# Whole decode-step trunk in split float32r: projections, windowed attention, short convolution, chunk MLP and merge, with side work interleaved on a virtual clock

A Trainium2 kernel in Tile, reviewed for correctness before it was run.

## The reference

~~~python
import jax, jax.numpy as jnp
from jax import lax
import numpy as np
D_MODEL = 1024
BATCH = 1
SEQ = 2048
DEPTH = 1
DEC_BATCH = 8
DEC_SEQ = 8
PAST_LEN = 2048
PAGE_SIZE = 128
N_HEADS = 8
N_KV_HEADS = 2
HEAD_DIM = 64
Q_GROUP = N_HEADS // N_KV_HEADS
ATTN_WIDTH = N_HEADS * HEAD_DIM
KV_WIDTH = N_KV_HEADS * HEAD_DIM
WINDOW = 128
CONV_WIDTH = D_MODEL // 2
CONV_K = 3
CHUNK = 128
MLP_WIDTH = D_MODEL // 2
N_SPATIAL_GROUPS = 4
SPATIAL_GROUP_DIM = MLP_WIDTH // N_SPATIAL_GROUPS
N_BRANCHES = 3
EPS = 1e-6
NEG_INF = -1e30
COL_SIZES = (ATTN_WIDTH, KV_WIDTH, KV_WIDTH, ATTN_WIDTH,
             CONV_WIDTH, CONV_WIDTH, CONV_WIDTH, CONV_WIDTH,
             MLP_WIDTH, MLP_WIDTH, MLP_WIDTH,
             N_BRANCHES * D_MODEL)
IN_COLS = sum(COL_SIZES)
kernel_name = "hybrid_swa_shortconv_chunkmlp_decode_step"
def _rmsnorm(x, w):
    xf = x.astype(jnp.float32)
    r = lax.rsqrt(jnp.mean(xf * xf, axis=-1, keepdims=True) + EPS)
    return (xf * r).astype(x.dtype) * w
def _alibi_slopes():
    h = jnp.arange(1, N_HEADS + 1, dtype=jnp.float32)
    return jnp.exp2(-8.0 * h / N_HEADS).reshape(N_KV_HEADS, Q_GROUP)
def _split_cols(h):
    parts = []
    start = 0
    for size in COL_SIZES:
        parts.append(h[..., start:start + size])
        start += size
    return parts
def _mixer_inputs(x, p):
    n, t = x.shape[0], x.shape[1]
    xn = _rmsnorm(x, p["norm_w"])
    h = jnp.einsum("btd,de->bte", xn, p["w_in"])
    q, k, v, z_a, gate_b, gate_c, h_b, z_b, u, v_c, z_c, g = _split_cols(h)
    q = _rmsnorm(q.reshape(n, t, N_KV_HEADS, Q_GROUP, HEAD_DIM), p["q_norm_w"])
    k = _rmsnorm(k.reshape(n, t, N_KV_HEADS, HEAD_DIM), p["k_norm_w"])
    v = v.reshape(n, t, N_KV_HEADS, HEAD_DIM)
    conv_in = gate_c * h_b
    v_c = _rmsnorm(v_c, p["v_norm_w"])
    gates = jax.nn.sigmoid(g + p["b_gate"]).reshape(n, t, N_BRANCHES, D_MODEL)
    return q, k, v, z_a, gate_b, conv_in, z_b, u, v_c, z_c, gates
def _sink_attend(q, k, v, dist, valid, sinks):
    s = jnp.einsum("...qkgd,...skd->...kgqs", q, k).astype(jnp.float32) * (HEAD_DIM ** -0.5)
    s = s - _alibi_slopes()[:, :, None, None] * dist.astype(jnp.float32)
    s = jnp.where(valid, s, NEG_INF)
    sink = sinks.astype(jnp.float32).reshape(N_KV_HEADS, Q_GROUP, 1, 1)
    mx = jnp.maximum(s.max(axis=-1, keepdims=True), sink)
    e = jnp.exp(s - mx)
    prob = e / (e.sum(axis=-1, keepdims=True) + jnp.exp(sink - mx))
    return jnp.einsum("...kgqs,...skd->...qkgd", prob.astype(v.dtype), v)
def _attn_prompt(q, k, v, sinks):
    b, s = q.shape[0], q.shape[1]
    nb = s // WINDOW
    qb = q.reshape(b, nb, WINDOW, N_KV_HEADS, Q_GROUP, HEAD_DIM)
    kb = k.reshape(b, nb, WINDOW, N_KV_HEADS, HEAD_DIM)
    vb = v.reshape(b, nb, WINDOW, N_KV_HEADS, HEAD_DIM)
    def with_prev(t):
        prev = jnp.concatenate([jnp.zeros_like(t[:, :1]), t[:, :-1]], axis=1)
        return jnp.concatenate([prev, t], axis=2)
    kk, vv = with_prev(kb), with_prev(vb)
    i = jnp.arange(WINDOW)[:, None]
    j = jnp.arange(2 * WINDOW)[None, :]
    dist = i + WINDOW - j
    band = (dist >= 0) & (dist < WINDOW)
    has_prev = (jnp.arange(nb)[:, None, None] > 0) | (j[None] >= WINDOW)
    valid = (band[None] & has_prev)[:, None, None]
    out = _sink_attend(qb, kk, vv, dist, valid, sinks)
    return out.reshape(b, s, ATTN_WIDTH)
def _attn_sample(q, k, v, cache_k, cache_v, sinks):
    n, t = q.shape[0], q.shape[1]
    w = cache_k.shape[1]
    kk = jnp.concatenate([cache_k, k], axis=1)
    vv = jnp.concatenate([cache_v, v], axis=1)
    i = jnp.arange(t)[:, None]
    j = jnp.arange(w + t)[None, :]
    dist = i + w - j
    valid = (dist >= 0) & (dist < WINDOW)
    out = _sink_attend(q, kk, vv, dist, valid, sinks)
    return out.reshape(n, t, ATTN_WIDTH), kk[:, -w:], vv[:, -w:]
def _causal_conv(prev, xc, w):
    t = xc.shape[1]
    xp = jnp.concatenate([prev, xc], axis=1)
    out = w[0] * xp[:, 0:t]
    for r in range(1, CONV_K):
        out = out + w[r] * xp[:, r:r + t]
    return out, xp[:, t:]
def _spatial_gate(u, v_c, w_s, b_s):
    n, t = u.shape[0], u.shape[1]
    length = min(t, CHUNK)
    nc = t // length
    mask = jnp.tril(jnp.ones((length, length), dtype=bool))
    wm = jnp.where(mask, w_s[:, :length, :length], 0.0)
    vb = v_c.reshape(n, nc, length, N_SPATIAL_GROUPS, SPATIAL_GROUP_DIM)
    sp = jnp.einsum("gts,bnsgc->bntgc", wm, vb) + b_s[:, :length].T[:, :, None]
    return u * sp.reshape(n, t, MLP_WIDTH)
def _merge(x, y_a, y_b, y_c, z_a, z_b, z_c, gates, p):
    a = jnp.einsum("bte,ed->btd", jax.nn.silu(z_a) * y_a, p["w_out_a"])
    b = jnp.einsum("bte,ed->btd", jax.nn.silu(z_b) * y_b, p["w_out_b"])
    c = jnp.einsum("bte,ed->btd", jax.nn.silu(z_c) * y_c, p["w_out_c"])
    m = gates[:, :, 0] * a + gates[:, :, 1] * b + gates[:, :, 2] * c
    return x + jnp.einsum("btd,de->bte", m, p["w_o"])
def setup_inputs(seed: int = 0) -> dict:
    key = jax.random.key(seed)
    ks = jax.random.split(key, 24)
    f32 = jnp.float32
    w_buf = min(WINDOW, PAST_LEN)
    def nrm(k, shape, scale):
        return jax.random.normal(k, shape, f32) * scale
    return {
        "x_prompt": nrm(ks[0], (BATCH, SEQ, D_MODEL), 1.0),
        "x_sample": nrm(ks[1], (DEC_BATCH, DEC_SEQ, D_MODEL), 1.0),
        "cache_k": nrm(ks[2], (DEPTH, DEC_BATCH, w_buf, N_KV_HEADS, HEAD_DIM), 1.0),
        "cache_v": nrm(ks[3], (DEPTH, DEC_BATCH, w_buf, N_KV_HEADS, HEAD_DIM), 1.0),
        "state_conv": nrm(ks[4], (DEPTH, DEC_BATCH, CONV_K - 1, CONV_WIDTH), 1.0),
        "norm_w": 1.0 + nrm(ks[5], (DEPTH, D_MODEL), 0.02),
        "w_in": nrm(ks[6], (DEPTH, D_MODEL, IN_COLS), D_MODEL ** -0.5),
        "b_gate": nrm(ks[7], (DEPTH, N_BRANCHES * D_MODEL), 0.02),
        "q_norm_w": 1.0 + nrm(ks[8], (DEPTH, HEAD_DIM), 0.02),
        "k_norm_w": 1.0 + nrm(ks[9], (DEPTH, HEAD_DIM), 0.02),
        "sinks": nrm(ks[10], (DEPTH, N_HEADS), 0.5),
        "conv_w": nrm(ks[11], (DEPTH, CONV_K, CONV_WIDTH), CONV_K ** -0.5),
        "v_norm_w": 1.0 + nrm(ks[12], (DEPTH, MLP_WIDTH), 0.02),
        "w_spatial": nrm(ks[13], (DEPTH, N_SPATIAL_GROUPS, CHUNK, CHUNK), CHUNK ** -0.5),
        "b_spatial": 1.0 + nrm(ks[14], (DEPTH, N_SPATIAL_GROUPS, CHUNK), 0.1),
        "w_out_a": nrm(ks[15], (DEPTH, ATTN_WIDTH, D_MODEL), ATTN_WIDTH ** -0.5),
        "w_out_b": nrm(ks[16], (DEPTH, CONV_WIDTH, D_MODEL), CONV_WIDTH ** -0.5),
        "w_out_c": nrm(ks[17], (DEPTH, MLP_WIDTH, D_MODEL), MLP_WIDTH ** -0.5),
        "w_o": nrm(ks[18], (DEPTH, D_MODEL, D_MODEL), D_MODEL ** -0.5),
    }
def reference(x_prompt, x_sample, cache_k, cache_v, state_conv, norm_w, w_in, b_gate,
              q_norm_w, k_norm_w, sinks, conv_w, v_norm_w, w_spatial, b_spatial,
              w_out_a, w_out_b, w_out_c, w_o):
    yp, ys = x_prompt, x_sample
    pk, pv, pc, sk, sv, sc, scv = [], [], [], [], [], [], []
    for l in range(DEPTH):
        p = {"norm_w": norm_w[l], "w_in": w_in[l], "b_gate": b_gate[l],
             "q_norm_w": q_norm_w[l], "k_norm_w": k_norm_w[l], "v_norm_w": v_norm_w[l],
             "w_out_a": w_out_a[l], "w_out_b": w_out_b[l], "w_out_c": w_out_c[l], "w_o": w_o[l]}
        q, k, v, z_a, gate_b, conv_in, z_b, u, v_c, z_c, gates = _mixer_inputs(yp, p)
        y_a = _attn_prompt(q, k, v, sinks[l])
        conv_out, conv_last = _causal_conv(
            jnp.zeros((yp.shape[0], CONV_K - 1, CONV_WIDTH), yp.dtype), conv_in, conv_w[l])
        y_c = _spatial_gate(u, v_c, w_spatial[l], b_spatial[l])
        w_p = min(WINDOW, yp.shape[1])
        pk.append(k[:, -w_p:])
        pv.append(v[:, -w_p:])
        pc.append(conv_last)
        yp = _merge(yp, y_a, gate_b * conv_out, y_c, z_a, z_b, z_c, gates, p)
        q, k, v, z_a, gate_b, conv_in, z_b, u, v_c, z_c, gates = _mixer_inputs(ys, p)
        y_a, new_k, new_v = _attn_sample(q, k, v, cache_k[l], cache_v[l], sinks[l])
        conv_out, conv_last = _causal_conv(state_conv[l], conv_in, conv_w[l])
        y_c = _spatial_gate(u, v_c, w_spatial[l], b_spatial[l])
        sk.append(new_k)
        sv.append(new_v)
        sc.append(conv_last)
        scv.append(v_c)
        ys = _merge(ys, y_a, gate_b * conv_out, y_c, z_a, z_b, z_c, gates, p)
    return (yp, ys, jnp.stack(pk), jnp.stack(pv), jnp.stack(pc),
            jnp.stack(sk), jnp.stack(sv), jnp.stack(sc), jnp.stack(scv))
_drawn_inputs = setup_inputs
def setup_inputs(seed=0):
    import zlib
    import numpy as np
    out = dict(_drawn_inputs(seed))
    spreads = {}
    factors = {'b_gate': 8.0, 'q_norm_w': 36.944, 'sinks': 33.808, 'v_norm_w': 8.33}
    for name, (base, spread) in spreads.items():
        noise = np.random.default_rng([zlib.crc32(name.encode()), seed]).standard_normal(out[name].shape)
        drawn = base * np.exp(spread * noise) if base else spread * noise
        out[name] = __import__('jax').numpy.asarray(drawn.astype(out[name].dtype))
    for name, factor in factors.items():
        out[name] = (out[name] * factor).astype(out[name].dtype)
    return out
~~~

## The kernel

A first version; none has passed the check yet.

The kernel computes the prompt and sample paths in four blocks of 512 or 576 tokens. Weights are streamed and split into high and low float32r parts, so that three fast matmuls stand in for one fp32 product. A virtual clock (`later`, `tick`, `flush`) places attention, spatial-gate and next-block normalisation pieces between the large GEMMs, which keeps the tensor engine fed. SBUF is shared by tags across phases, and PE and SP follow the order of the code while Tile schedules the other engines.

~~~python
import heapq
from contextlib import ExitStack
import numpy as np
import concourse.bass as bass
import concourse.tile as tile
from concourse import mybir
from concourse._compat import with_exitstack
F32 = mybir.dt.float32
F32R = mybir.dt.float32r
AF = mybir.ActivationFunctionType
ALU = mybir.AluOpType
AX = mybir.AxisListType
P = 128
D = 1024
SEQ = 2048
NS, TS = 8, 8
NTS = NS * TS
NT = SEQ + NTS
HD = 64
EPS = 1e-6
KT = D // P
SLOPES = [2.0 ** -(h + 1) for h in range(8)]
TMAX = 576
WE = 1024
RAWS = 3
AHEAD = 2
UNIT_EVERY = 2.0
AT_QUERIES, AT_SCORES, AT_PROBS, PROBS_EVERY, AT_VALUES = 0.25, 1.75, 3.5, 0.5, 5.25
FIRST_UNIT = 0.75
AT_SPATIAL, SPATIAL_EVERY, SPATIAL_AFTER = 2.0, 0.3, 0.35
NEG = -1e30
SBS = [
    (0, 4, [(0, 512)], False),
    (4, 4, [(0, 512)], False),
    (8, 4, [(0, 512)], False),
    (12, 4, [(0, 288), (288, 576)], True),
]
@with_exitstack
def trunk_kernel(ctx: ExitStack, tc: tile.TileContext, A, O):
    nc = tc.nc
    consts = ctx.enter_context(tc.tile_pool(name="consts", bufs=1))
    res = ctx.enter_context(tc.tile_pool(name="res", bufs=1))
    wts = ctx.enter_context(tc.tile_pool(name="wts", bufs=4))
    raws = ctx.enter_context(tc.tile_pool(name="raws", bufs=RAWS))
    tmps = ctx.enter_context(tc.tile_pool(name="tmps", bufs=5))
    small = ctx.enter_context(tc.tile_pool(name="small", bufs=4))
    psum = ctx.enter_context(tc.tile_pool(name="psum", bufs=1, space=bass.MemoryType.PSUM))
    def ps_mm():
        return psum.tile([P, 512], F32, tag="mm", name="ps_mm", bufs=3)
    def ps_tp():
        return psum.tile([P, 512], F32, tag="tp", name="ps_tp", bufs=2)
    def tmp(name, shape, tag="tmp", bufs=5):
        n = int(np.prod(shape[1:]))
        assert n <= 580
        t = tmps.tile([P, 580], F32, tag=tag, name=name, bufs=bufs)[:, :n]
        if len(shape) == 3:
            t = t.rearrange("p (a b) -> p a b", a=shape[1])
        elif len(shape) == 4:
            t = t.rearrange("p (a b c) -> p a b c", a=shape[1], b=shape[2])
        return t
    def side(name, shape):
        return tmp(name, shape, "side", 2)
    clock = [0.0]
    pending, pieces = [], []
    def later(delay, fn):
        heapq.heappush(pending, (clock[0] + delay, len(pieces)))
        pieces.append(fn)
    def tick(d):
        clock[0] += d
        while pending and pending[0][0] <= clock[0] + 1e-6:
            pieces[heapq.heappop(pending)[1]]()
    def flush():
        while pending:
            pieces[heapq.heappop(pending)[1]]()
    def order():
        for _ in SBS:
            for j in range(6):
                yield "wn", j
            for j in range(28):
                yield "wt", j
            for j in range(6, 10):
                yield "wn", j
            for j in range(24):
                yield "wt", 28 + j
                yield "wout", j
            for j in range(KT):
                yield "wo", j
    units = [(n, j, A[n][j]) for n, j in order()]
    loaded, ready, taken = [], [], [0]
    ahead = dict(loads=0, splits=0)
    def load_to(j):
        while len(loaded) < min(j, len(units)):
            src = units[len(loaded)][2]
            raw = raws.tile([P, WE], F32, tag="raw", name="raw")
            nc.sync.dma_start(raw[:, : src.shape[1]], src)
            loaded.append(raw)
    def split_to(j):
        while len(ready) < min(j, len(units)):
            i = len(ready)
            load_to(i + 1)
            n = units[i][2].shape[1]
            wh = wts.tile([P, WE], F32R, tag="wh", name="wh")
            wl = wts.tile([P, WE], F32R, tag="wl", name="wl")
            split(wh[:, :n], wl[:, :n], loaded[i][:, :n])
            loaded[i] = None
            ready.append((wh, wl))
            load_to(i + 1 + ahead["loads"])
    def take(name, j):
        i = taken[0]
        assert units[i][:2] == (name, j), (units[i][:2], name, j)
        taken[0] += 1
        split_to(i + 1 + ahead["splits"])
        w = ready[i]
        ready[i] = None
        return w
    def const(name):
        src = A[name]
        t = consts.tile(list(src.shape), F32, name="c_" + name)
        nc.sync.dma_start(t, src)
        return t
    mhalf = consts.tile([P, 8], F32, name="mhalf")
    nc.gpsimd.memset(mhalf, -0.5)
    xh = res.tile([P, KT, TMAX], F32R, name="xh")
    xl = res.tile([P, KT, TMAX], F32R, name="xl")
    kst = res.tile([P, 2, 5, P], F32R, name="kst")
    vst = res.tile([P, 5 * 256 + 128], F32R, name="vst")
    hist = consts.tile([P, 4, 2], F32, name="hist")
    consts.tile([P, 48], F32, name="pad")
    nc.vector.memset(hist, 0.0)
    def rstd(out, ssq, n, width):
        nc.gpsimd.tensor_scalar(out, ssq, 1.0 / width, EPS, ALU.mult, ALU.add)
        nc.gpsimd.tensor_tensor(out, out, mhalf[: out.shape[0], :n], ALU.pow)
    def split(hi, lo, src):
        nc.scalar.copy(hi, src)
        nc.vector.tensor_tensor(lo, src, hi.bitcast(F32), ALU.subtract)
    def gemm_t(ps, w, kts, rh, rl, c0, c1):
        wh, wl = w
        o = ps[:, : c1 - c0]
        for k in range(kts):
            ws = slice(k * P, (k + 1) * P)
            nc.tensor.matmul(o, wh[:, ws], rh(k, c0, c1), start=k == 0, stop=False)
            nc.tensor.matmul(o, wh[:, ws], rl(k, c0, c1), start=False, stop=False)
            nc.tensor.matmul(o, wl[:, ws], rh(k, c0, c1), start=False, stop=k == kts - 1)
            if k % 2:
                tick((c1 - c0) / 512 * 0.25)
    xr = (lambda k, a, b: xh[:, k, a:b], lambda k, a, b: xl[:, k, a:b])
    def t_tiles(j, chunks):
        w = take("wt", j)
        for c0, c1 in chunks:
            ps = ps_mm()
            gemm_t(ps, w, KT, *xr, c0, c1)
            yield ps[:, : c1 - c0], c0, c1
    def xrstd(sb):
        t0, _, chunks, _ = SBS[sb]
        n = chunks[-1][1]
        tiles = [(c, min(c + P, n)) for c in range(0, n, P)]
        st = {"x": res.tile([P, 4 * TMAX], F32, tag="za", name="xbuf")}
        st["r"] = res.tile([P, TMAX], F32, tag="acc", name="acc")[:, :n]
        r = small.tile([P, 8], F32, tag="xr", name="xr")
        def piece(j, c0, c1):
            w = c1 - c0
            x = st["x"][:w, j % 2 * D:(j % 2 + 1) * D]
            nc.sync.dma_start(x, A["xn"][t0 * P + c0:t0 * P + c1])
            nc.scalar.activation(x, x, AF.Square, accum_out=r[:w, j:j + 1])
        def fin():
            for j0, j1, w in ((0, n // P, P), (n // P, len(tiles), n % P)):
                if w and j1 > j0:
                    rstd(r[:w, j0:j1], r[:w, j0:j1], j1 - j0, D)
        def spread():
            for t in (tiles[:4], tiles[4:]):
                if t:
                    ps = ps_tp()
                    b = t[0][0]
                    for c0, c1 in t:
                        w = c1 - c0
                        nc.tensor.transpose(
                            ps[:, c0 - b:c1 - b], r[:w, c0 // P:c0 // P + 1].broadcast_to([w, P]), ident[:w, :w]
                        )
                    nc.scalar.copy(st["r"][:, b:t[-1][1]], ps[:, : t[-1][1] - b])
        return st, [lambda j=j, c=c: piece(j, *c) for j, c in enumerate(tiles)] + [fin, spread]
    def xsplit(sb, st):
        t0, _, chunks, _ = SBS[sb]
        n = chunks[-1][1]
        def load(k):
            st[k] = st["x"][:, k % 4 * TMAX:k % 4 * TMAX + n]
            nc.sync.dma_start(st[k], A["xt"][k, :, t0 * P:t0 * P + n])
        def piece(k):
            if not k:
                for j in range(4):
                    load(j)
            x = st[k]
            nc.vector.scalar_tensor_tensor(x, x, nw[:, k:k + 1], st["r"], ALU.mult, ALU.mult)
            split(xh[:, k, :n], xl[:, k, :n], x)
            if k < 4:
                load(k + 4)
        return [lambda k=k: piece(k) for k in range(KT)]
    def first_block():
        xin = res.tile([P, 8 * TMAX], F32, tag="mh", name="xin")
        xnat = res.tile([P, 8 * TMAX], F32, tag="ml", name="xnat")
        r = small.tile([P, 8], F32, tag="xr", name="xr")
        rbuf = res.tile([P, 4 * TMAX], F32, tag="za", name="xrbuf")
        view = lambda t, i: t[:, i * D:(i + 1) * D].rearrange("p (k t) -> p k t", k=KT)
        def load(i, natural):
            if natural:
                nc.sync.dma_start(xnat[:, i * D:(i + 1) * D], A["xn"][i * P:(i + 1) * P])
            else:
                nc.sync.dma_start(view(xin, i), A["xt"][:, :, i * P:(i + 1) * P].rearrange("k p t -> p k t"))
        def piece(i):
            sq, x = xnat[:, i * D:(i + 1) * D], view(xin, i)
            nc.scalar.activation(sq, sq, AF.Square, accum_out=r[:, i:i + 1])
            rstd(r[:, i:i + 1], r[:, i:i + 1], 1, D)
            ps = ps_tp()
            nc.tensor.transpose(ps[:, 0:P], r[:, i:i + 1].broadcast_to([P, P]), ident)
            ts = slice(i * P, (i + 1) * P)
            rb = rbuf[:, ts]
            nc.scalar.copy(rb, ps[:, 0:P])
            for k in range(KT):
                nc.vector.scalar_tensor_tensor(x[:, k], x[:, k], nw[:, k:k + 1], rb, ALU.mult, ALU.mult)
                split(xh[:, k, ts], xl[:, k, ts], x[:, k])
            if i == 3:
                ahead.update(loads=RAWS, splits=AHEAD)
        return load, piece
    def natural(o, i, rows, units, n=256):
        ts = slice(i * P, i * P + rows)
        for k in range(KT):
            wh, wl = units[k // 4]
            ws = slice((k % 4) * n, (k % 4 + 1) * n)
            nc.tensor.matmul(o, xh[:, k, ts], wh[:, ws], start=k == 0, stop=False)
            nc.tensor.matmul(o, xh[:, k, ts], wl[:, ws], start=False, stop=False)
            nc.tensor.matmul(o, xl[:, k, ts], wh[:, ws], start=False, stop=k == KT - 1)
            if k % 4 == 3:
                tick(0.25)
        return o
    def nunits(chunk):
        return [take("wn", 2 * chunk + j) for j in range(2)]
    def wide_outs(n, sample):
        outs = [ps_mm()[:, :] for _ in range(n + sample - 3)]
        outs += [psum.tile([P, 512], F32, tag=t, name="wide" + t, bufs=1)[:, :] for t in ("S0", "S1", "pv")]
        return [(o[:NTS] if i == n else o[:, :], NTS if i == n else P) for i, o in enumerate(outs)]
    def wide(j0, outs):
        for u in range(4):
            wh, wl = take("wn", j0 + u)
            for i, (o, rows) in enumerate(outs):
                ts = slice(i * P, i * P + rows)
                for kk in range(2):
                    k = 2 * u + kk
                    ws = slice(kk * 512, (kk + 1) * 512)
                    nc.tensor.matmul(o, xh[:, k, ts], wh[:, ws], start=k == 0, stop=False)
                    nc.tensor.matmul(o, xh[:, k, ts], wl[:, ws], start=False, stop=False)
                    nc.tensor.matmul(o, xl[:, k, ts], wh[:, ws], start=False, stop=k == KT - 1)
                tick(0.25)
                if u == 3:
                    yield i, o, rows
    def head_rstd(src, rows, nh, tag):
        sq = side("sq", [P, nh * HD])
        nc.scalar.activation(sq[:rows], src, AF.Square)
        s = small.tile([P, nh], F32, tag=tag + "s", name=tag + "s")
        nc.vector.tensor_reduce(s[:rows], sq[:rows].rearrange("p (h d) -> p h d", d=HD), AX.X, ALU.add)
        r = small.tile([P, nh], F32, tag=tag + "r", name=tag + "r")
        rstd(r[:rows], s[:rows], nh, HD)
        return r
    def kv_phase(sb, prepare):
        t0, ntile, _, sample = SBS[sb]
        if sb:
            nc.vector.tensor_copy(kst[:, :, 0, :], kst[:, :, 4, :].bitcast(F32))
            nc.vector.tensor_copy(vst[:, 0:256], vst[:, 1024:1280].bitcast(F32))
        w = nunits(0)
        abuf = res.tile([P, 4 * TMAX], F32, tag="br2h", name="abuf")
        samp = {"abuf": abuf}
        knw = abuf[:, 1024:1152]
        if sample:
            nc.sync.dma_start(knw, A["knw"])
        def keys(i, rows, kd):
            ps = ps_tp()
            for g in range(2):
                nc.tensor.transpose(
                    ps[:, g * rows:(g + 1) * rows], kd[:rows, g].rearrange("p a d -> p (a d)"), ident[:rows, :rows]
                )
            pv = ps[:, : 2 * rows].rearrange("p (g t) -> p g t", g=2)
            if i == ntile:
                kts = abuf[:, 1152:1152 + NTS]
                for g in range(2):
                    hs = slice(g * HD, (g + 1) * HD)
                    nc.scalar.activation(kts[hs], pv[hs, g], AF.Copy, scale=knw2[hs])
                samp["kts"] = kts
                return
            kk = kst[:, :, i + 1, :]
            nc.scalar.activation(kk, pv, AF.Copy, scale=knw2)
            nc.vector.scalar_tensor_tensor(kk[HD:], pv[HD:], knw2[HD:], kk[HD:].bitcast(F32), ALU.mult, ALU.subtract)
        for i in range(ntile + sample):
            rows = NTS if i == ntile else P
            if prepare and i + 1 < ntile:
                later(0.25, lambda i=i: prepare(i + 1))
            o = natural(ps_mm()[:rows, :256], i, rows, w)
            r = head_rstd(o[:, 0:128], rows, 2, "k")
            kd = tmp("kd", [P, 2, 2, HD])
            nc.vector.tensor_tensor(
                kd[:rows],
                o[:, 0:128].rearrange("p (g d) -> p g d", d=HD).unsqueeze(2).broadcast_to([rows, 2, 2, HD]),
                r[:rows].unsqueeze(2).unsqueeze(3).broadcast_to([rows, 2, 2, HD]),
                ALU.mult,
            )
            last = i == ntile
            if last or t0 + i == SEQ // P - 1:
                kvo = tmp("kvo", [P, 2, 2, HD])
                nc.vector.tensor_tensor(
                    kvo[:rows, 0], kd[:rows, :, 0, :], knw[:rows].rearrange("p (g d) -> p g d", d=HD), ALU.mult
                )
                nc.scalar.copy(kvo[:rows, 1], o[:, 128:256].rearrange("p (g d) -> p g d", d=HD))
                if last:
                    for nm, j in (("sk", 0), ("sv", 1)):
                        nc.sync.dma_start(O[nm][:, P - TS:, :], kvo[:rows, j].rearrange("p g d -> p (g d)"))
                else:
                    nc.sync.dma_start(O["pk"], kvo[:, 0].rearrange("p g d -> p (g d)"))
                    nc.sync.dma_start(O["pv"], kvo[:, 1].rearrange("p g d -> p (g d)"))
            if last:
                vs = abuf[:NTS, 1280:1408]
                nc.scalar.copy(vs, o[:, 128:256])
                samp["vs"] = vs
            else:
                b = (i + 1) * 256
                vhi = vst[:, b:b + 384].rearrange("p (g c) -> p g c", g=2)[:, :, 0:HD]
                vps = o[:, 128:256].rearrange("p (g d) -> p g d", d=HD)
                nc.scalar.copy(vhi, vps)
                nc.vector.tensor_tensor(
                    vst[:, b + 64:b + 192].rearrange("p (g c) -> p g c", g=2), vps, vhi.bitcast(F32), ALU.subtract
                )
            later(1.0, lambda i=i, rows=rows, kd=kd: keys(i, rows, kd))
        return samp
    def q_phase(sb, samp):
        _, ntile, _, sample = SBS[sb]
        qn = res.tile([P, 4 * TMAX], F32, tag="br2l", name="qn")
        abuf = samp["abuf"]
        samp["q"] = [x[:NTS, 2048:2304] for x in (qn, abuf)]
        for i, o, rows in wide(2, wide_outs(ntile, sample)):
            r = head_rstd(o, rows, 8, "q")
            for g in range(2):
                gs = slice(g * 256, (g + 1) * 256)
                dst = samp["q"][g] if i == ntile else qn[:, i * 512 + g * 256: i * 512 + (g + 1) * 256]
                nc.vector.scalar_tensor_tensor(
                    dst.rearrange("p (h d) -> p h d", d=HD),
                    o[:, gs].rearrange("p (h d) -> p h d", d=HD),
                    HD ** -0.5,
                    r[:rows, 4 * g:4 * g + 4].unsqueeze(2).broadcast_to([rows, 4, HD]),
                    ALU.mult,
                    ALU.mult,
                )
        return qn, abuf
    def attention(sb, qn, abuf, za, br, start, every):
        t0, ntile, _, _ = SBS[sb]
        rbuf = res.tile([P, 4 * 1024], F32R, tag="mh", name="rbuf")
        for p in range(2):
            nc.gpsimd.memset(rbuf[HD:, p * 1024 + 512:(p + 1) * 1024].bitcast(F32), 0.0)
        sbuf = res.tile([P, 8 * TMAX], F32, tag="ml", name="sbuf")
        state = {}
        def slots(u):
            p = u % 2
            return dict(
                y=abuf[:, u // 2 % 2 * 512:(u // 2 % 2 + 1) * 512],
                hh=rbuf[:, p * 1024: p * 1024 + 512],
                ll=rbuf[:, p * 1024 + 512:(p + 1) * 1024],
                pt=[(rbuf[:, 2048 + k * 1024: 2560 + k * 1024], rbuf[:, 2560 + k * 1024: 3072 + k * 1024]) for k in (0, 1)],
                s=sbuf[:, p * 1024:(p + 1) * 1024].rearrange("p (h k) -> p h k", h=4),
            )
        def queries(i, g, b):
            ps = ps_tp()
            q0 = i * 512 + g * 256
            for a in range(2):
                nc.tensor.transpose(ps[:, a * P:(a + 1) * P], qn[:, q0 + a * P:q0 + (a + 1) * P], ident)
            hh = b["hh"].rearrange("p (a e t) -> p a e t", a=2, e=2)
            ll = b["ll"].rearrange("p (a e t) -> p a e t", a=2, e=2)
            for e in range(2):
                es = slice(e * HD, (e + 1) * HD)
                src = ps[es, 0:256].rearrange("p (a t) -> p a t", a=2)
                for half in (es, slice((1 - e) * HD, (2 - e) * HD)):
                    nc.scalar.activation(hh[half, :, e], src, AF.Copy, scale=qnw2[es])
                nc.vector.scalar_tensor_tensor(
                    ll[0:HD, :, e], src, qnw2[es], hh[es, :, e].bitcast(F32), ALU.mult, ALU.subtract
                )
        def scores(i, g, b, kbs):
            k0 = kbs[0] * P
            sps = [psum.tile([P, 2, 256], F32, tag=f"S{j}", name=f"sp{j}", bufs=1) for j in range(2)]
            sp = [sps[h // 2][:, h % 2] for h in range(4)]
            s = b["s"]
            for h in range(4):
                rhs = kst[:, g, i + kbs[0]: i + 2, :]
                hs = slice(h * P, (h + 1) * P)
                nc.tensor.matmul(sp[h][:, k0:], b["hh"][:, hs], rhs, start=True, stop=False)
                nc.tensor.matmul(sp[h][:, k0:], b["ll"][:, hs], rhs, start=False, stop=True)
            for h in range(4):
                nc.vector.scalar_tensor_tensor(
                    s[:, h, k0:], negdist[:, k0:], SLOPES[4 * g + h], sp[h][:, k0:], ALU.mult, ALU.add
                )
            nm = small.tile([P, 4], F32, tag="nm", name="nm")
            nc.vector.tensor_reduce(nm, s[:, :, k0:], AX.X, ALU.max, negate=True)
            nc.vector.tensor_tensor(nm, nm, nsinkb[:, 4 * g:4 * g + 4], ALU.min)
            den = small.tile([P, 4], F32, tag="den", name="den")
            for h in range(4):
                nc.scalar.activation(
                    s[:, h, k0:], s[:, h, k0:], AF.Exp, bias=nm[:, h:h + 1], accum_out=den[:, h:h + 1]
                )
            es = small.tile([P, 4], F32, tag="es", name="es")
            nc.vector.tensor_tensor(es, sinkb[:, 4 * g:4 * g + 4], nm, ALU.add)
            nc.scalar.activation(es, es, AF.Exp)
            nc.vector.tensor_tensor(den, den, es, ALU.add)
            nc.vector.reciprocal(den, den)
            for h in range(4):
                nc.vector.tensor_scalar_mul(s[:, h, k0:], s[:, h, k0:], den[:, h:h + 1])
        def probs(kb, b):
            ps = ps_tp()
            for h in range(4):
                nc.tensor.transpose(ps[:, h * P:(h + 1) * P], b["s"][:, h, kb * P:(kb + 1) * P], ident)
            split(*b["pt"][kb], ps)
        def values(i, g, b, kbs):
            pv = psum.tile([P, 512], F32, tag="pv", name="pv", bufs=1)
            for kb in kbs:
                vw = vst[:, (i + kb) * 256 + g * P:(i + kb) * 256 + (g + 1) * P]
                nc.tensor.matmul(pv, vw, b["pt"][kb][0], start=kb == kbs[0], stop=False)
                nc.tensor.matmul(pv, vw, b["pt"][kb][1], start=False, stop=kb == 1)
            a, z = (slice(0, HD), slice(HD, P)) if g == 0 else (slice(HD, P), slice(0, HD))
            y = b["y"]
            nc.scalar.copy(y[a], pv[z])
            nc.vector.tensor_tensor(y[a], pv[a], y[a], ALU.add)
            if g:
                ts = slice(i * P, (i + 1) * P)
                y = y.rearrange("p (h t) -> p h t", h=4)
                nc.vector.tensor_tensor(y, y, za[:, :, ts], ALU.mult)
                split(br[0][0][:, :, ts], br[0][1][:, :, ts], y)
        for u in range(2 * ntile):
            i, g = divmod(u, 2)
            b = slots(u)
            kbs = (0, 1) if t0 + i else (1,)
            t = start + every * u
            d = 0 if u else FIRST_UNIT
            later(t + AT_QUERIES, lambda i=i, g=g, b=b: queries(i, g, b))
            later(t + d + AT_SCORES, lambda i=i, g=g, b=b, kbs=kbs: scores(i, g, b, kbs))
            for kb in kbs:
                later(t + d / 2 + AT_PROBS + PROBS_EVERY * kb, lambda kb=kb, b=b: probs(kb, b))
            later(t + d / 2 + AT_VALUES, lambda i=i, g=g, b=b, kbs=kbs: values(i, g, b, kbs))
        return sbuf
    def sample_attention(samp, sbuf, za, br):
        cv, kc = sbuf[:, 2048:3072], sbuf[:, 3072:4096]
        qts = sbuf[:, 4096:4352]
        zas = sbuf[:, 4352:4608].rearrange("p (c t) -> p c t", c=4)
        st = {}
        w = P + NTS
        def queries():
            q = samp["q"]
            ps = ps_tp()
            for h in range(8):
                nc.tensor.transpose(
                    ps[0:HD, h * NTS:(h + 1) * NTS], q[h // 4][:, (h % 4) * HD:(h % 4 + 1) * HD], ident[:NTS, :NTS]
                )
            for g in range(2):
                nc.scalar.activation(
                    qts[g * HD:(g + 1) * HD].rearrange("p (n h t) -> p h n t", n=NS, h=4),
                    ps[0:HD, g * 256:(g + 1) * 256].rearrange("p (h n t) -> p h n t", h=4, n=NS),
                    AF.Copy,
                    scale=qnw2[0:HD],
                )
            nc.vector.tensor_copy(zas, za[:, :, 512:576])
        def scores(g):
            kts = samp["kts"]
            sp = psum.tile([P, 2, 256], F32, tag="S0", name="sps", bufs=1)
            gs = slice(g * HD, (g + 1) * HD)
            for n in range(NS):
                nn, j = divmod(n, 4)
                lhs = qts[gs, n * 32:(n + 1) * 32]
                rs = slice(32 * j, 32 * j + 32)
                nc.tensor.matmul(sp[rs, nn, 0:P], lhs, kc[gs, n * P:(n + 1) * P], start=True, stop=True)
            for nn in range(2):
                nc.tensor.matmul(sp[:, nn, P:w], qts[gs, nn * P:(nn + 1) * P], kts[gs], start=True, stop=True)
            s = sbuf[:, g * 1024:g * 1024 + 2 * w].rearrange("p (a b) -> p a b", a=2)
            nc.sync.dma_start(s, A["biass"][:, g])
            nc.vector.tensor_tensor(s, sp[:, :, 0:w], s, ALU.add)
            nm = small.tile([P, 2], F32, tag="snm", name="snm", bufs=2)
            nc.vector.tensor_reduce(nm, s, AX.X, ALU.max, negate=True)
            nc.vector.tensor_tensor(nm, nm, nsinks_s[:, g:g + 1].broadcast_to([P, 2]), ALU.min)
            den = small.tile([P, 2], F32, tag="sden", name="sden", bufs=2)
            for nn in range(2):
                nc.scalar.activation(s[:, nn], s[:, nn], AF.Exp, bias=nm[:, nn:nn + 1], accum_out=den[:, nn:nn + 1])
            es = small.tile([P, 2], F32, tag="ses", name="ses", bufs=2)
            nc.vector.tensor_tensor(es, nm, sinks_s[:, g:g + 1].broadcast_to([P, 2]), ALU.add)
            nc.scalar.activation(es, es, AF.Exp)
            nc.vector.tensor_tensor(den, den, es, ALU.add)
            nc.vector.reciprocal(den, den)
            for nn in range(2):
                nc.vector.tensor_scalar_mul(s[:, nn], s[:, nn], den[:, nn:nn + 1])
            st["s", g] = s
        def probs(g):
            s = st["s", g]
            ps = ps_tp()
            for nn in range(2):
                nc.tensor.transpose(ps[:, nn * P:(nn + 1) * P], s[:, nn, 0:P], ident)
                nc.tensor.transpose(ps[0:NTS, 256 + nn * P:256 + (nn + 1) * P], s[:, nn, P:w], ident)
            pts = sbuf[:, g * 1024 + 512:(g + 1) * 1024]
            nc.scalar.copy(pts[:, 0:256], ps[:, 0:256])
            nc.scalar.copy(pts[0:NTS, 256:512], ps[0:NTS, 256:512])
            st["p", g] = pts
        def values():
            yps = psum.tile([P, 4, NTS], F32, tag="pv", name="yps", bufs=1)
            vs = samp["vs"]
            for g in range(2):
                pts = st["p", g]
                gs = slice(g * HD, (g + 1) * HD)
                nc.tensor.matmul(
                    yps[gs].rearrange("p h (n t) -> p n h t", n=NS), vs[:, gs], pts[0:NTS, 256:512], start=True, stop=False
                )
                for n in range(NS):
                    nn, j = divmod(n, 4)
                    c = nn * P + 32 * j
                    nc.tensor.matmul(
                        yps[gs, :, n * TS:(n + 1) * TS],
                        cv[:, n * P + g * HD:n * P + (g + 1) * HD],
                        pts[:, c:c + 32],
                        start=False,
                        stop=n == NS - 1,
                    )
            ts = slice(512, 512 + NTS)
            nc.vector.tensor_tensor(zas, yps, zas, ALU.mult)
            split(br[0][0][:, :, ts], br[0][1][:, :, ts], zas)
        nc.sync.dma_start(cv, A["cv"])
        nc.sync.dma_start(kc, A["kc"])
        later(0.0, queries)
        later(0.5, lambda: scores(0))
        later(1.5, lambda: scores(1))
        later(3.0, lambda: probs(0))
        later(4.0, lambda: probs(1))
        later(5.0, values)
    def conv_phase(sb, br):
        _, _, chunks, sample = SBS[sb]
        n = chunks[-1][1]
        for c in range(4):
            cs = tmp("cs", [P, n])
            for ps, c0, c1 in t_tiles(4 + 4 * c, chunks):
                nc.scalar.copy(cs[:, c0:c1], ps)
            cin = tmp("cin", [P, n + 2])
            nc.vector.tensor_copy(cin[:, 0:2], hist[:, c])
            for ps, c0, c1 in t_tiles(5 + 4 * c, chunks):
                nc.vector.tensor_tensor(cin[:, 2 + c0:2 + c1], ps, cs[:, c0:c1], ALU.mult)
            nc.vector.tensor_copy(hist[:, c], cin[:, 512:514])
            t1 = tmp("t1", [P, n])
            nc.vector.tensor_scalar_mul(t1[:, 0:512], cin[:, 0:512], cw[:, c, 0:1])
            for r in (1, 2):
                nc.vector.scalar_tensor_tensor(
                    t1[:, 0:512], cin[:, r:r + 512], cw[:, c, r:r + 1], t1[:, 0:512], ALU.mult, ALU.add
                )
            if sample:
                sc = small.tile([P, NS, TS + 2], F32, tag="scin", name="scin", bufs=1)
                nc.sync.dma_start(sc[:, :, 0:2], A["state"][:, c])
                nc.vector.tensor_copy(sc[:, :, 2:], cin[:, 514:578].rearrange("p (n t) -> p n t", n=NS))
                t1s = t1[:, 512:576].rearrange("p (n t) -> p n t", n=NS)
                nc.vector.tensor_scalar_mul(t1s, sc[:, :, 0:TS], cw[:, c, 0:1])
                for r in (1, 2):
                    nc.vector.scalar_tensor_tensor(t1s, sc[:, :, r:r + TS], cw[:, c, r:r + 1], t1s, ALU.mult, ALU.add)
                nc.sync.dma_start(O["sc"][:, c], sc[:, :, TS:])
                nc.sync.dma_start(O["pc"][:, c], hist[:, c])
            for ps, c0, c1 in t_tiles(6 + 4 * c, chunks):
                nc.vector.tensor_tensor(t1[:, c0:c1], ps, t1[:, c0:c1], ALU.mult)
            z = tmp("z", [P, n])
            for ps, c0, c1 in t_tiles(7 + 4 * c, chunks):
                nc.scalar.activation(z[:, c0:c1], ps, AF.Silu)
            nc.vector.tensor_tensor(t1, t1, z, ALU.mult)
            split(br[1][0][:, c, :n], br[1][1][:, c, :n], t1)
    def chunk_phase(sb, br, samp_args):
        _, ntile, chunks, sample = SBS[sb]
        flush()
        if sample:
            sample_attention(*samp_args)
            tick(0)
        suc = res.tile([P, 4, TMAX], F32, tag="za", name="suc")
        for c in range(4):
            for ps, c0, c1 in t_tiles(20 + 2 * c, chunks):
                nc.scalar.activation(suc[:, c, c0:c1], ps, AF.Silu)
            for ps, c0, c1 in t_tiles(21 + 2 * c, chunks):
                nc.vector.tensor_tensor(suc[:, c, c0:c1], ps, suc[:, c, c0:c1], ALU.mult)
        flush()
        br2 = [res.tile([P, 4, TMAX], F32R, tag="br2" + x, name="br2" + x) for x in "hl"]
        br.append(br2)
        vbuf = res.tile([P, 4 * 1024], F32R, tag="mh", name="vbuf")
        def mixed(i, rows, t, gg):
            ts = slice(i * P, i * P + rows)
            t = t[:, gg]
            nc.vector.tensor_tensor(t, t, suc[:, gg, ts], ALU.mult)
            split(br2[0][:, gg, ts], br2[1][:, gg, ts], t)
        def spatial_sample(vn):
            ps = ps_tp()
            for g in range(4):
                gs = slice(g * P, (g + 1) * P)
                nc.tensor.matmul(ps[:, g * NTS:(g + 1) * NTS], vn[:NTS, gs], wsd[:, g, :], start=True, stop=True)
            t = side("sp", [P, 4, NTS])
            nc.vector.tensor_tensor(
                t.rearrange("p g (n t) -> p g n t", n=NS),
                ps[:, 0:256].rearrange("p (g n t) -> p g n t", g=4, n=NS),
                bsb[:, :, 0:TS].unsqueeze(2).broadcast_to([P, 4, NS, TS]),
                ALU.add,
            )
            mixed(ntile, NTS, t, slice(0, 4))
        def spatial(i, vh, vl, t, gg):
            ps = ps_tp()
            for g in range(gg.start, gg.stop):
                o, gs = ps[:, (g - gg.start) * 256:(g - gg.start + 1) * 256], slice(g * P, (g + 1) * P)
                nc.tensor.matmul(o, vh[:, gs], wsp[:, g, 0:2], start=True, stop=False)
                nc.tensor.matmul(o, vl[:, gs], wsp[:, g, 1:3], start=False, stop=True)
            p2 = ps.rearrange("p (g a t) -> p g a t", g=2, a=2)
            nc.vector.tensor_tensor(t[:, gg], p2[:, :, 0], bsb[:, gg], ALU.add)
            nc.vector.tensor_tensor(t[:, gg], p2[:, :, 1], t[:, gg], ALU.add)
            if gg.stop == 4:
                mixed(i, P, t, slice(0, 4))
        for i, o, rows in wide(6, wide_outs(ntile, sample)):
            ssq = small.tile([P, 1], F32, tag="vssq", name="vssq")
            vn = tmp("vn", [P, 512])
            nc.scalar.activation(vn[:rows], o, AF.Square, accum_out=ssq[:rows])
            r = small.tile([P, 1], F32, tag="vr", name="vr")
            rstd(r[:rows], ssq[:rows], 1, 512)
            nc.vector.scalar_tensor_tensor(vn[:rows], o, r[:rows], vnw[:rows], ALU.mult, ALU.mult)
            if i == ntile:
                nc.sync.dma_start(O["scv"], vn[:rows])
                later(AT_SPATIAL + SPATIAL_AFTER * i, lambda vn=vn: spatial_sample(vn))
            else:
                v0 = i * 1024
                vh, vl = vbuf[:, v0:v0 + 512], vbuf[:, v0 + 512:v0 + 1024]
                split(vh, vl, vn)
                t = side("sp", [P, 4, P])
                for j in range(2):
                    gg = slice(2 * j, 2 * j + 2)
                    later(AT_SPATIAL + SPATIAL_AFTER * i + SPATIAL_EVERY * j, lambda a=(i, vh, vl, t, gg): spatial(*a))
    def keep(new, old):
        tc.keep_in_program_order(nc.scalar.dma_start(O[new][:, : P - TS, :], A[old][:, TS:, :]))
    def gate_phase(sb, br):
        chunks = SBS[sb][2]
        n = chunks[-1][1]
        m = None
        for d in range(KT):
            acc = None
            for b in range(3):
                wg = take("wt", 28 + 3 * d + b)
                t = tmp("t", [P, n])
                for c0, c1 in chunks:
                    pg = ps_mm()
                    gemm_t(pg, wg, KT, *xr, c0, c1)
                    nc.scalar.activation(t[:, c0:c1], pg[:, : c1 - c0], AF.Sigmoid, bias=bg[:, 8 * b + d:8 * b + d + 1])
                if d == 0 and b == 2:
                    flush()
                    m = [res.tile([P, KT, TMAX], F32R, tag="m" + x, name="m" + x) for x in "hl"]
                    if sb + 1 < len(SBS):
                        st, xpieces = xrstd(sb + 1)
                        for j, p in enumerate(xpieces):
                            later(2.0 + 4.0 * j, p)
                    if not sb:
                        later(4.0, lambda: keep("sk", "ck"))
                        later(12.0, lambda: keep("sv", "cvr"))
                wo = take("wout", 3 * d + b)
                brr = (lambda k, x, y, b=b: br[b][0][:, k, x:y], lambda k, x, y, b=b: br[b][1][:, k, x:y])
                for c0, c1 in chunks:
                    pa = ps_mm()
                    gemm_t(pa, wo, 4, *brr, c0, c1)
                    nc.vector.tensor_tensor(t[:, c0:c1], pa[:, : c1 - c0], t[:, c0:c1], ALU.mult)
                if acc is None:
                    acc = t
                else:
                    nc.vector.tensor_tensor(acc, acc, t, ALU.add)
            split(m[0][:, d, :n], m[1][:, d, :n], acc)
        flush()
        if sb + 1 < len(SBS):
            for j, p in enumerate(xsplit(sb + 1, st)):
                later(0.25 + 0.75 * j, p)
        return m
    def out_phase(sb, m):
        t0, _, chunks, _ = SBS[sb]
        n = chunks[-1][1]
        mr = (lambda k, a, b: m[0][:, k, a:b], lambda k, a, b: m[1][:, k, a:b])
        for e in range(KT):
            xt = tmp("xt", [P, n])
            nc.sync.dma_start(xt, A["xt"][e, :, t0 * P:t0 * P + n])
            w = take("wo", e)
            for c0, c1 in chunks:
                ps = ps_mm()
                gemm_t(ps, w, KT, *mr, c0, c1)
                nc.vector.tensor_tensor(xt[:, c0:c1], ps[:, : c1 - c0], xt[:, c0:c1], ALU.add)
            nc.sync.dma_start(O["yt"][e, :, t0 * P:t0 * P + n], xt)
        flush()
    load, prepare = first_block()
    load(0, True)
    nw = const("nw")
    ident = const("ident")
    load_to(1)
    load(0, False)
    load_to(2)
    split_to(1)
    prepare(0)
    split_to(2)
    for i in range(1, 4):
        load(i, True)
        load(i, False)
    load_to(2 + RAWS)
    knw2 = const("knw2")
    qnw2 = const("qnw2")
    negdist = const("negdist")
    sinkb = const("sinkb")
    bg = const("bg")
    cw = const("cw")
    vnw = const("vnw")
    bsb = const("bsb")
    sinks_s = const("sinks_s")
    nsinkb = consts.tile([P, 8], F32, name="nsinkb")
    nc.vector.tensor_scalar_mul(nsinkb, sinkb, -1.0)
    nsinks_s = consts.tile([P, 2], F32, name="nsinks_s")
    nc.vector.tensor_scalar_mul(nsinks_s, sinks_s, -1.0)
    wsp = consts.tile([P, 4, 3, P], F32R, name="wsp")
    wsd = consts.tile([NTS, 4, NTS], F32, name="wsd")
    def spatial_weights():
        wsr = tmp("wsr", [P, 4, P])
        nc.sync.dma_start(wsr, A["wst"])
        nc.gpsimd.affine_select(
            out=wsr, in_=wsr, pattern=[[0, 4], [1, P]], compare_op=ALU.is_ge, fill=0.0, base=0, channel_multiplier=-1
        )
        split(wsp[:, :, 0], wsp[:, :, 1], wsr)
        nc.scalar.copy(wsp[:, :, 2], wsr)
        nc.gpsimd.memset(wsd, 0.0)
        for n in range(NS):
            nc.sync.dma_start(wsd[n * TS:(n + 1) * TS, :, n * TS:(n + 1) * TS], A["wst"][0:TS, :, 0:TS])
        nc.gpsimd.affine_select(
            out=wsd, in_=wsd, pattern=[[0, 4], [1, NTS]], compare_op=ALU.is_ge, fill=0.0, base=0, channel_multiplier=-1
        )
    for sb in range(len(SBS)):
        chunks, sample = SBS[sb][2:]
        samp = kv_phase(sb, None if sb else prepare)
        qn, abuf = q_phase(sb, samp)
        flush()
        if not sb:
            spatial_weights()
        za = res.tile([P, 4, TMAX], F32, tag="za", name="za")
        br = [[res.tile([P, 4, TMAX], F32R, tag=f"br{b}{x}", name=f"br{b}{x}") for x in "hl"] for b in range(2)]
        sbuf = attention(sb, qn, abuf, za, br, 0.0, UNIT_EVERY)
        for c in range(4):
            for ps, c0, c1 in t_tiles(c, chunks):
                nc.scalar.activation(za[:, c, c0:c1], ps, AF.Silu)
        conv_phase(sb, br)
        chunk_phase(sb, br, (samp, sbuf, za, br))
        m = gate_phase(sb, br)
        out_phase(sb, m)
_OUTS = {
    "yt": (KT, P, NT),
    "pk": (P, P),
    "pv": (P, P),
    "pc": (P, 4, 2),
    "sk": (NS, P, P),
    "sv": (NS, P, P),
    "sc": (P, 4, NS, 2),
    "scv": (NTS, 512),
}
def _tiles(w):
    k, m = w.shape
    return w.reshape(k // P, P, m // P, P).transpose(2, 1, 0, 3).reshape(m // P, P, k)
def _layout(i):
    f = np.float32
    a = {}
    xp = np.asarray(i["x_prompt"])[0]
    xs = np.asarray(i["x_sample"]).reshape(NTS, D)
    a["xn"] = np.concatenate([xp, xs], 0)
    a["xt"] = a["xn"].T.reshape(KT, P, NT)
    a["nw"] = np.asarray(i["norm_w"])[0].reshape(KT, P).T
    w = np.asarray(i["w_in"])[0]
    sizes = (512, 128, 128, 512, 512, 512, 512, 512, 512, 512, 512, 3072)
    names = ("q", "k", "v", "za", "B", "C", "h", "zb", "u", "vc", "zc", "g")
    at = np.cumsum((0,) + sizes)
    c = {n: w[:, at[j]:at[j + 1]] for j, n in enumerate(names)}
    perm = np.concatenate([np.r_[t * HD:(t + 1) * HD, (4 + t) * HD:(5 + t) * HD] for t in range(4)])
    tl = {n: _tiles(c[n]) for n in ("B", "C", "h", "zb", "u", "zc", "g")}
    order = list(_tiles(c["za"][:, perm]))
    for t in range(4):
        order += [tl["C"][t], tl["h"][t], tl["B"][t], tl["zb"][t]]
    for t in range(4):
        order += [tl["zc"][t], tl["u"][t]]
    for d in range(KT):
        order += [tl["g"][8 * b + d] for b in range(3)]
    a["wt"] = np.stack(order)
    kv = np.concatenate([c["k"], c["v"]], 1).reshape(2, 4, P, 256)
    a["wn"] = np.concatenate(
        [kv.transpose(0, 2, 1, 3).reshape(2, P, 1024)]
        + [x.reshape(4, 2, P, 512).transpose(0, 2, 1, 3).reshape(4, P, 1024) for x in (c["q"], c["vc"])]
    )
    wa = np.asarray(i["w_out_a"])[0][perm]
    wo3 = [_tiles(x) for x in (wa, np.asarray(i["w_out_b"])[0], np.asarray(i["w_out_c"])[0])]
    a["wout"] = np.stack([wo3[b][d] for d in range(KT) for b in range(3)])
    a["wo"] = _tiles(np.asarray(i["w_o"])[0])
    a["bg"] = np.asarray(i["b_gate"])[0].reshape(24, P).T
    qw, kw = np.asarray(i["q_norm_w"])[0], np.asarray(i["k_norm_w"])[0]
    a["qnw2"] = np.concatenate([qw, qw])[:, None]
    a["knw2"] = np.concatenate([kw, kw])[:, None]
    a["knw"] = np.broadcast_to(np.concatenate([kw, kw]), (P, P))
    sk = np.asarray(i["sinks"])[0]
    a["sinkb"] = np.broadcast_to(sk, (P, 8))
    a["sinks_s"] = np.tile(np.repeat(sk.reshape(2, 4).T, TS, 0), (4, 1))
    a["vnw"] = np.broadcast_to(np.asarray(i["v_norm_w"])[0], (P, 512))
    a["bsb"] = np.broadcast_to(np.asarray(i["b_spatial"])[0], (P, 4, P))
    a["cw"] = np.asarray(i["conv_w"])[0].reshape(3, 4, P).transpose(2, 1, 0)
    a["wst"] = np.asarray(i["w_spatial"])[0].transpose(2, 0, 1)
    a["state"] = np.asarray(i["state_conv"])[0].reshape(NS, 2, 4, P).transpose(3, 2, 0, 1)
    ck, cv = np.asarray(i["cache_k"])[0], np.asarray(i["cache_v"])[0]
    a["ck"] = ck.reshape(NS, P, P)
    a["cvr"] = cv.reshape(NS, P, P)
    a["kc"] = ck.transpose(2, 3, 0, 1).reshape(P, NS * P)
    a["cv"] = cv.transpose(1, 0, 2, 3).reshape(P, NS * P)
    a["ident"] = np.eye(P, dtype=f)
    q, k = np.arange(P)[:, None], np.arange(2 * P)[None]
    dist = q + P - k
    a["negdist"] = np.where((dist >= 0) & (dist < P), -dist, -1e33).astype(f)
    bias = np.full((P, 2, 2, P + NTS), NEG, f)
    for j in range(4):
        for h in range(4):
            for t in range(TS):
                r = 32 * j + TS * h + t
                for g in range(2):
                    for nn in range(2):
                        for s in range(P):
                            if t + P - s < P:
                                bias[r, g, nn, s] = -SLOPES[4 * g + h] * (t + P - s)
                        for s in range(t + 1):
                            bias[r, g, nn, P + (4 * nn + j) * TS + s] = -SLOPES[4 * g + h] * (t - s)
    a["biass"] = bias
    return {n: np.ascontiguousarray(x) for n, x in a.items()}
def kernel(**inputs):
    import concourse.bacc as bacc
    from concourse.bass_utils import run_bass_kernel_spmd
    a = _layout(inputs)
    nc = bacc.Bacc("TRN2", target_bir_lowering=False, num_devices=1, dynamic_dma_scratch_size=1024)
    arrays, A, O = {}, {}, {}
    for n, x in a.items():
        arrays[f"in_{n}"] = x
        A[n] = nc.dram_tensor(f"in_{n}", x.shape, mybir.dt.from_np(x.dtype), kind="ExternalInput").ap()
    for n, s in _OUTS.items():
        O[n] = nc.dram_tensor(f"out_{n}", s, F32, kind="ExternalOutput").ap()
    with tile.TileContext(nc) as tc:
        with tc.manual_schedule(engines={mybir.EngineType.PE, mybir.EngineType.SP}):
            trunk_kernel(tc, A, O)
    r = run_bass_kernel_spmd(nc, [arrays], core_ids=[0]).results[0]
    o = {n: np.asarray(r[f"out_{n}"]) for n in _OUTS}
    y = o["yt"].reshape(D, NT).T
    kv = lambda x, n: x.reshape(1, n, P, 2, HD)
    return (
        np.ascontiguousarray(y[:SEQ]).reshape(1, SEQ, D),
        np.ascontiguousarray(y[SEQ:]).reshape(NS, TS, D),
        kv(o["pk"], 1),
        kv(o["pv"], 1),
        np.ascontiguousarray(o["pc"].transpose(2, 1, 0)).reshape(1, 1, 2, 512),
        kv(o["sk"], NS),
        kv(o["sv"], NS),
        np.ascontiguousarray(o["sc"].transpose(2, 3, 1, 0)).reshape(1, NS, 2, 512),
        o["scv"].reshape(1, NS, TS, 512),
    )
~~~

## The check

The check is the build for the chip, then a run in the instruction-level simulator with its race detector on. The run must end, and the outputs must be finite and agree with the reference within bounds. The ways it can end:

A. it passes
B. a data race: two accesses to the same memory (SBUF, PSUM or DRAM) that nothing orders, a PSUM bank conflict among them
C. a semaphore race: a wait that different increments can meet, or an increment or clear that is not ordered with a wait and can change what the wait sees
D. deadlock or hang: instructions wait on each other for ever, whether the build finds the cycle, the simulator stops, or the run times out
E. NaN or inf turns up in an output or on the way
F. wrong values: finite, but they differ from the reference by more than the check allows
G. a read of memory that was never written or still holds another tile's data, or an access out of bounds
H. the build refuses the kernel: no space, an operand or instruction that the hardware rules do not allow, or a check of the builder such as low-precision accumulation
I. the chip stops the program with an error

## The review, before the run

**Space.** Per partition, `res` takes 151296 bytes, `wts` 32768, `raws` 12288, `tmps` 16352, `small` about 1.8 KB and `consts` about 13.4 KB. The total is near 227.9 KB against 229376 less the 1024-byte scratch, so it is tight but fits. PSUM uses 3 `mm` + 2 `tp` + `S0`, `S1`, `pv` = 8 banks.

**Weight stream.** `order()` matches the takes: wn 0–5, wt 0–27, wn 6–9, alternating wt/wout, then wo. At most three splits are live past the consumer in four slots. Raw i+3 waits only for split i, which comes earlier in the code, so SP has no cycle.

**Shared tags.**
- `za`: xrbuf, za, suc, xbuf. `sample_attention` copies `zas` during `tick(0)`, before `suc` is written.
- `br2h`/`br2l`: abuf and qn are finished at the second `flush()` of `chunk_phase`.
- `mh`/`ml`: each handover follows a flush or the end of a GEMM.
- `side`: spatial pieces fall at 2 + 0.6i + 0.3j, so one tile is live at a time. `tmp` stays within five.

**PSUM groups.** Score, spatial and sample groups in one bank run one after another. In sample `values`, the two g groups lie in different quadrants, so `start=True` for g=1 leaves g=0's written bits alone (the Trainium skill, "PSUM — Partial Sum Buffer").

**Layouts.** `kst` holds k high over k low; `hh` is duplicated in both halves and `ll` has a zeroed upper half. The vst order [hi, lo, lo, hi] agrees with `a, z` in `values`. Head permutation, conv history, sample bias rows, spatial mask and output transposes agree with the reference. Block 0 of `kst`/`vst` is not read in the first tile because `kbs` is `(1,)`.

**Numerics.** Masked scores stay finite (1e33 times a slope), and the row maximum includes the sink. The three-product split is sensible for the large q weights.

**Attention piece order (least trust).** `hh`, `ll` and `s` alternate by `p = u % 2`, but `pt=[(rbuf[:, 2048 + k * 1024: ...` depends only on `k`. All units share the two probability buffers, so `values(u)` must be emitted before `probs` of unit u+1 for the same `kb`.

In steady state this holds: `values(u)` is at 2u + 5.25, and the next `probs(0)` is at 2u + 2 + 3.5 = 2u + 5.5.

The first unit is shifted by `d = 0 if u else FIRST_UNIT`, so d = 0.75 for u = 0:
- u=0: scores 2.5, probs 3.875 and 4.375, values 0.375 + 5.25 = 5.625.
- u=1 (d = 0): scores 3.75, probs 5.5 and 6.0, values 7.25.

The heap pops 5.5 before 5.625 whatever the tick size. All entries are pushed at one clock value, so even one coarse tick or a `flush()` keeps that order. Unit 1's `split(*b["pt"][0], ps)` therefore overwrites `pt[0]` before unit 0's `values` reads it.

Tile preserves the order of the code for these conflicting accesses, so this is no race and no uninitialised read. PE simply reads unit 1's probabilities.

Block 0 escapes: its first two units have `kbs == (1,)`, and `probs(1)` of unit 1 comes at 6.0, after 5.625. In blocks 1, 2 and 3, `kbs` is `(0, 1)`. Heads 0–3 of tokens 512–639, 1024–1151 and 1536–1663 then combine group 0's previous-block values with group 1's probabilities. `pt[1]` is still correct, so the weights no longer even sum to one.

The softmax is sharp with q weights near 37, so the error in `y_a` is of order one. It reaches `yt` through `w_out_a` and `w_o` at a few tenths on 384 rows. Everything stays finite.

**Remaining doubts.** Some operands differ in rank from their partners (`[P,2,128]` rhs into `[P,256]`, the `[8,8,128]` DMA from `[64,128]`), and the unwritten `pad` tile could trouble the builder.

Chances: A 6%, B 3%, C 1%, D 6%, E 2%, F 72%, G 4%, H 5%, I 1%.

Forecast: F

## The result

The version gave wrong values.

~~~text
output 0 (1, 2048, 1024): relative error 3.907e-02 (under 2e-2 is asked for); farthest at (0, 524, 180): 1.870021939277649 for 3.2327046394348145
output 1 (8, 8, 1024): relative error 9.418e-07 (under 2e-2 is asked for); farthest at (5, 4, 999): 1.7148103713989258 for 1.7148199081420898
output 2 (1, 1, 128, 2, 64): relative error 4.368e-07 (under 2e-2 is asked for); farthest at (0, 0, 76, 1, 39): 3.359008312225342 for 3.3590052127838135
output 3 (1, 1, 128, 2, 64): relative error 4.874e-07 (under 2e-2 is asked for); farthest at (0, 0, 76, 1, 33): -1.8494206666946411 for -1.8494172096252441
output 4 (1, 1, 2, 512): relative error 6.251e-07 (under 2e-2 is asked for); farthest at (0, 0, 0, 201): 4.52457857131958 for 4.524574279785156
output 5 (1, 8, 128, 2, 64): relative error 1.122e-07 (under 2e-2 is asked for); farthest at (0, 3, 127, 1, 43): -2.410971164703369 for -2.410968780517578
output 6 (1, 8, 128, 2, 64): relative error 1.186e-07 (under 2e-2 is asked for); farthest at (0, 3, 121, 0, 48): 2.9526426792144775 for 2.952639102935791
output 7 (1, 8, 2, 512): relative error 7.998e-07 (under 2e-2 is asked for); farthest at (0, 3, 0, 191): 5.109140872955322 for 5.109132766723633
output 8 (1, 8, 8, 512): relative error 4.650e-07 (under 2e-2 is asked for); farthest at (0, 0, 0, 356): 20.930051803588867 for 20.93002700805664
~~~

## The repair

A later version passed the same check. Against the failing version:

~~~diff
--- before.py
+++ after.py
@@ -255,10 +255,10 @@
         sq = side("sq", [P, nh * HD])
         nc.scalar.activation(sq[:rows], src, AF.Square)
         s = small.tile([P, nh], F32, tag=tag + "s", name=tag + "s")
-        nc.vector.tensor_reduce(s[:rows], sq[:rows].rearrange("p (h d) -> p h d", d=HD), AX.X, ALU.add)
+        summed = nc.vector.tensor_reduce(s[:rows], sq[:rows].rearrange("p (h d) -> p h d", d=HD), AX.X, ALU.add)
         r = small.tile([P, nh], F32, tag=tag + "r", name=tag + "r")
         rstd(r[:rows], s[:rows], nh, HD)
-        return r
+        return r, summed
     def kv_phase(sb, prepare):
         t0, ntile, _, sample = SBS[sb]
         if sb:
@@ -292,7 +292,7 @@
             if prepare and i + 1 < ntile:
                 later(0.25, lambda i=i: prepare(i + 1))
             o = natural(ps_mm()[:rows, :256], i, rows, w)
-            r = head_rstd(o[:, 0:128], rows, 2, "k")
+            r, _ = head_rstd(o[:, 0:128], rows, 2, "k")
             kd = tmp("kd", [P, 2, 2, HD])
             nc.vector.tensor_tensor(
                 kd[:rows],
@@ -332,8 +332,7 @@
         qn = res.tile([P, 4 * TMAX], F32, tag="br2l", name="qn")
         abuf = samp["abuf"]
         samp["q"] = [x[:NTS, 2048:2304] for x in (qn, abuf)]
-        for i, o, rows in wide(2, wide_outs(ntile, sample)):
-            r = head_rstd(o, rows, 8, "q")
+        def scale(i, o, rows, r):
             for g in range(2):
                 gs = slice(g * 256, (g + 1) * 256)
                 dst = samp["q"][g] if i == ntile else qn[:, i * 512 + g * 256: i * 512 + (g + 1) * 256]
@@ -345,6 +344,14 @@
                     ALU.mult,
                     ALU.mult,
                 )
+        waiting = None
+        for i, o, rows in wide(2, wide_outs(ntile, sample)):
+            r, summed = head_rstd(o, rows, 8, "q")
+            if waiting:
+                with tc.issue_after(summed.ins):
+                    scale(*waiting)
+            waiting = (i, o, rows, r)
+        scale(*waiting)
         return qn, abuf
     def attention(sb, qn, abuf, za, br, start, every):
         t0, ntile, _, _ = SBS[sb]
@@ -436,7 +443,7 @@
             later(t + d + AT_SCORES, lambda i=i, g=g, b=b, kbs=kbs: scores(i, g, b, kbs))
             for kb in kbs:
                 later(t + d / 2 + AT_PROBS + PROBS_EVERY * kb, lambda kb=kb, b=b: probs(kb, b))
-            later(t + d / 2 + AT_VALUES, lambda i=i, g=g, b=b, kbs=kbs: values(i, g, b, kbs))
+            later(t + AT_VALUES, lambda i=i, g=g, b=b, kbs=kbs: values(i, g, b, kbs))
         return sbuf
     def sample_attention(samp, sbuf, za, br):
         cv, kc = sbuf[:, 2048:3072], sbuf[:, 3072:4096]
~~~

## Which parts matter

Each of these was run through the same check:

- only the part of the repair at lines 295 to 295 (from `r = head_rstd(o[:, 0:128], rows, 2, "k")`) of the failing version: was refused by the build ("ValueError: too many values to unpack (expected 2) /   line 837, in kernel: trunk_kernel(tc, A, O) /   line 728, in trunk_kernel: samp = kv_phase(sb, None if sb else prepare)")
- only the part of the repair at lines 335 to 336 (from `for i, o, rows in wide(2, wide_outs(ntile, sample)):`) of the failing version: was refused by the build ("AssertionError: (('wn', 2), 'wt', 0) /   line 836, in kernel: trunk_kernel(tc, A, O) /   line 736, in trunk_kernel: for ps, c0, c1 in t_tiles(c, chunks):")
- only the part of the repair at lines 439 to 439 (from `later(t + d / 2 + AT_VALUES, lambda i=i, g=g, b=b, kbs=kbs: values(i, `) of the failing version: passed the check

## Why

**The fault.** `attention` emits its work through a heap ordered by clock time. Two lines disagree about how units overlap.

- `pt=[(rbuf[:, 2048 + k * 1024: 2560 + k * 1024], ...) for k in (0, 1)]` depends on `k` only. Every unit therefore shares one pair of probability buffers per key block, unlike `hh`, `ll` and `s`, which alternate with `p = u % 2`. So `values(u)` must be emitted before the `probs` of unit u+1 for the same key block.
- `later(t + d / 2 + AT_VALUES, ...)` delays the values of the first unit, because `d = 0 if u else FIRST_UNIT`.

With `UNIT_EVERY` 2.0 the times after the common start are:

| unit | probs(0) | probs(1) | values |
|---|---|---|---|
| 0 | 0.375 + 3.5 = 3.875 | 4.375 | 0.375 + 5.25 = 5.625 |
| 1 | 2 + 3.5 = 5.5 | 6.0 | 7.25 |
| 2 | 7.5 | 8.0 | 9.25 |

From unit 1 on, each `values` is 0.25 ahead of the next `probs(0)`. Only for unit 0 is the order reversed: 5.5 comes before 5.625. All attention pieces of a block are pushed at one clock value, and `tick` and `flush` both pop by time, so the size of a tick cannot change this.

Unit 1 is group 1 of the same query tile. Its `split(*b["pt"][kb], ps)` fills `pt[0]` first. Then `values` of unit 0 multiplies group 0's previous-block values by group 1's probabilities. `pt[1]` is still unit 0's own, since its next write is at 6.0.

**How it shows.** In block 0 units 0 and 1 have `kbs` equal to `(1,)`, so `pt[0]` is not involved. Blocks 1 to 3 begin with the tiles at tokens 512, 1024 and 1536, and those tiles are hit. The farthest element, `(0, 524, 180)`, lies in the first of them. `sample_attention` keeps its probabilities in `pts`, a part of `sbuf`, and not in `pt`, and output 1 agrees to 9.418e-07. The caches, the conv states and `scv` do not pass through `pt`, and they agree too. No race is reported, because the accesses are ordered as the code emits them. The code itself has the wrong order.

**The repair.** The run of the part at line 439 alone passed, so `later(t + AT_VALUES, ...)` is sufficient. It puts unit 0's `values` at 5.25, after its own `probs(1)` at 4.375 and before unit 1's `probs(0)` at 5.5. That cures the order for every unit. The margin is 0.25, and it still lives in constants: no assertion or second buffer enforces it.

The rest (`head_rstd` returning `summed`, the unpacking in `kv_phase`, the `scale` and `waiting` code with `tc.issue_after` in `q_phase`) is not needed for the values.

- The line 295 part alone was refused, because `head_rstd` still returned one value there.
- The part at 335 to 336 alone was refused, because nothing then consumed `wide(2, ...)` and the weight order stood at `('wn', 2)`.

These refusals concern the split of the diff and say nothing about the fault.

**Not settled.** The message names only one bad element, so errors in the tiles at 1024 and 1536 are inferred from the same arithmetic. What the `q_phase` change gains is not shown.

## On a chip

Yes, it would do harm: the overwrite is in the order in which the kernel emits its instructions, so a chip that follows that order and its dependencies would compute the same wrong attention rows, with no error raised. This rests on the code; no chip run is shown.

## The review in hindsight

The review found the fault and chose the right letter. The deciding step was to notice that `pt` depends only on `k` while its neighbours alternate with `p`. It then worked out the heap times with `FIRST_UNIT` included: "The heap pops 5.5 before 5.625 whatever the tick size." It checked that steady state is sound, that block 0 escapes through `kbs == (1,)`, and that the result is an ordered overwrite, not a race. The reported element at token 524 lies in the first range it named, 512–639.

One weak spot is the size estimate, "at a few tenths on 384 rows", which was asserted without arithmetic. The farthest element is off by about 1.36, though the typical error on those rows is not shown. The remaining doubts about operand rank and the unwritten `pad` tile came to nothing: the kernel built and ran.

## What to carry to other kernels

When pieces of work are placed by time offsets, list for each shared buffer the time of its last read by one unit and its next write by the following unit, and include any special offset for the first unit. A schedule that is right in steady state can reverse at the first trip, as 5.625 against 5.5 did here. Check which buffers alternate by unit and which do not. Automatic dependency tracking keeps the order in which the code emits conflicting accesses, so a wrong order there gave finite wrong values and no race report.
